# A change to a kernel

A Trainium2 kernel in raw Bass. Each change is traced through the code before it is run; then its result is given, and at the end why.

## The inputs

From the reference program:

~~~python
D_MODEL = 2048
BATCH = 1
SEQ = 512
DEPTH = 1
HEAD_DIM = 128
N_FOX_HEADS = 8
N_NSA_HEADS = 8
N_NSA_KV_HEADS = 2
NSA_GROUP = N_NSA_HEADS // N_NSA_KV_HEADS
FOX_WIDTH = N_FOX_HEADS * HEAD_DIM
NSA_WIDTH = N_NSA_HEADS * HEAD_DIM
NSA_KV_WIDTH = N_NSA_KV_HEADS * HEAD_DIM
MIX_WIDTH = FOX_WIDTH + NSA_WIDTH
N_BRANCH = 3
CMP_BLOCK = 32
CMP_STRIDE = 16
SEL_BLOCK = 64
N_SEL = 8
WINDOW = 512
Q_BLOCK = 128
N_BUCKETS = 32
MAX_DISTANCE = 128
D_FF = -(-(8 * D_MODEL) // (3 * 256)) * 256
N_MOD = 6
IN_SPLITS = (FOX_WIDTH, FOX_WIDTH, FOX_WIDTH, N_FOX_HEADS, NSA_WIDTH,
             N_BRANCH * NSA_KV_WIDTH, N_BRANCH * NSA_KV_WIDTH, N_BRANCH * N_NSA_HEADS)
IN_WIDTH = 3 * FOX_WIDTH + N_FOX_HEADS + NSA_WIDTH + 2 * N_BRANCH * NSA_KV_WIDTH + N_BRANCH * N_NSA_HEADS
SCALE = HEAD_DIM ** -0.5
EPS = 1e-6
NEG = -1e30
FORCE = 1e6
kernel_name = 'hymba_fox_nsa_adaln_block'
_drawn_inputs = setup_inputs
def setup_inputs(seed: int = 0) -> dict:
    key = jax.random.key(seed)
    ks = jax.random.split(key, 20)
    nrm = lambda k, shape, sc: jax.random.normal(k, shape, jnp.float32) * sc
    gain = lambda k, shape: 1.0 + 0.02 * jax.random.normal(k, shape, jnp.float32)
    return {
        'x': nrm(ks[0], (BATCH, SEQ, D_MODEL), 1.0),
        'c': nrm(ks[1], (BATCH, D_MODEL), 1.0),
        'ada_w': nrm(ks[2], (DEPTH, D_MODEL, N_MOD * D_MODEL), 0.02),
        'ada_b': nrm(ks[3], (DEPTH, N_MOD * D_MODEL), 0.02),
        'norm1_gain': gain(ks[4], (DEPTH, D_MODEL)),
        'norm2_gain': gain(ks[5], (DEPTH, D_MODEL)),
        'w_in': nrm(ks[6], (DEPTH, D_MODEL, IN_WIDTH), D_MODEL ** -0.5),
        'fox_f_bias': jax.random.uniform(ks[7], (DEPTH, N_FOX_HEADS), jnp.float32, 1.0, 4.0),
        'fox_q_gain': gain(ks[8], (DEPTH, HEAD_DIM)),
        'fox_k_gain': gain(ks[9], (DEPTH, HEAD_DIM)),
        'nsa_q_gain': gain(ks[10], (DEPTH, HEAD_DIM)),
        'nsa_k_gain': gain(ks[11], (DEPTH, N_BRANCH, HEAD_DIM)),
        'nsa_cmp_pos': nrm(ks[12], (DEPTH, 2, CMP_BLOCK, HEAD_DIM), 0.1),
        'nsa_cmp_w1': nrm(ks[13], (DEPTH, 2, CMP_BLOCK * HEAD_DIM, HEAD_DIM), (CMP_BLOCK * HEAD_DIM) ** -0.5),
        'nsa_cmp_w2': nrm(ks[14], (DEPTH, 2, HEAD_DIM, HEAD_DIM), HEAD_DIM ** -0.5),
        'rel_bias': nrm(ks[15], (N_BUCKETS, N_NSA_HEADS), 0.1),
        'mix_out_gain': gain(ks[16], (DEPTH, MIX_WIDTH)),
        'w_out': nrm(ks[17], (DEPTH, MIX_WIDTH, D_MODEL), MIX_WIDTH ** -0.5),
        'ffn_w_gate': nrm(ks[18], (DEPTH, D_MODEL, D_FF), D_MODEL ** -0.5),
        'ffn_w_up': nrm(jax.random.fold_in(ks[18], 1), (DEPTH, D_MODEL, D_FF), D_MODEL ** -0.5),
        'ffn_w_down': nrm(ks[19], (DEPTH, D_FF, D_MODEL), D_FF ** -0.5),
    }
def setup_inputs(seed=0):
    import zlib
    import numpy as np
    out = dict(_drawn_inputs(seed))
    spreads = {}
    factors = {'norm1_gain': 7.249,
     'norm2_gain': 4.745,
     'fox_q_gain': 8.0,
     'fox_k_gain': 8.0,
     'nsa_q_gain': 8.0,
     'nsa_k_gain': 8.0,
     'rel_bias': 6.188,
     'mix_out_gain': 5.473}
    for name, (base, spread) in spreads.items():
        noise = np.random.default_rng([zlib.crc32(name.encode()), seed]).standard_normal(out[name].shape)
        drawn = base * np.exp(spread * noise) if base else spread * noise
        out[name] = jnp.asarray(drawn.astype(out[name].dtype))
    for name, factor in factors.items():
        out[name] = (out[name] * factor).astype(out[name].dtype)
    return out
~~~

## The kernel

This version passes the check below. Parts that the changes do not touch are left out, as marked.

~~~python
from contextlib import ExitStack
import numpy as np
import concourse.bass as bass
from concourse import mybir
F32 = mybir.dt.float32
F32R = mybir.dt.float32r
BF16 = mybir.dt.bfloat16
ALU = mybir.AluOpType
ACT = mybir.ActivationFunctionType
AX = mybir.AxisListType
P = 128
S = 512
ST = S // P
# ... lines 14 to 49 left out
            slots = slots[2:]
        n = ADA_STEPS // 2
        for i, slot in enumerate(slots):
            plan[slot] = range(first + i * n // len(slots), first + (i + 1) * n // len(slots))
    return plan
def hybrid_layer(nc, A, out):
    with ExitStack() as ctx:
        base = (nc.sbuf_base + 63) // 64 * 64
        RH, RQ = base, base + 65536
        RW = RQ + 57344
        RX = RW + 32768
        RM = RX + 32768
        def at(name, shape, dt, offset):
            return nc.alloc_sbuf_tensor_at(name, shape, dt, offset=offset)
        def sem(name):
            return ctx.enter_context(nc.semaphore(name))
        hhi = at("hhi", [P, KT, S], F32R, RH)
        hlo = at("hlo", [P, KT, S], F32R, RH + 32768)
        xnat = at("xnat", [P, ST, D], F32, RH)
        xn = at("xn", [P, KT, S], F32, RH + 32768)
        sq_first = at("sq_first", [P, D], F32, RH + 32768)
        cmp_bias = at("cmp_bias", [NCMP, NH, S], F32, RH + 49152)
        rel = at("rel", [P, NH, S], F32, RH + 16384)
        rel_rev = at("rel_rev", [P, NH, S], F32, RW)
        w1 = [at(f"w1_{b}", [P, CB, P], F32, RH + 32768 * b) for b in range(2)]
        xt0 = at("xt0", [P, KT, S], F32, RQ + 16384)
        acc_first = at("acc_first", [P, 2, 2 * ACW], F32, RQ + 8192)
        partial = at("partial", [P, S], F32, RQ + 12288)
        wsmall_hi = at("wsmall_hi", [P, KT, NSMALL], F32R, RQ + 49152)
        wsmall_lo = at("wsmall_lo", [P, KT, NSMALL], F32R, RQ + 51200)
        wsmall = at("wsmall", [P, KT, NSMALL], F32, RQ + 53248)
        fl = at("fl", [NSMALL, S], F32, RQ + 53248)
        fl2 = at("fl2", [NSMALL, S], F32, RQ + 55296)
        fq = at("fq", [P, NH, S], F32, RQ)
        fk = at("fk", [P, NH, S], F32, RQ + 16384)
        fv = at("fv", [P, ST, 2 * CW], F32, RQ + 32768)
        nq = at("nq", [P, NH, S], F32, RQ + 16384)
        nk = at("nk", [P, NH, S], F32, RQ + 32768)
        nv = at("nv", [P, ST, CW], F32, RQ + 49152)
        silu_g = at("silu_g", [P, 4, S], F32, RQ)
        ghi = at("ghi", [P, 4, S], F32R, RQ + 8192)
        glo = at("glo", [P, 4, S], F32R, RQ + 16384)
        gfull = at("gfull", [P, 4, S], F32, RQ + 24576)
        ostage = at("ostage", [P, 2, ST, CW], F32, RQ + 32768)
        stage = at("stage", [P, NSTAGE, CK, CW], F32, RW)
        whi = at("whi", [P, NW, CK, CW], F32R, RW + 16384)
        wlo = at("wlo", [P, NW, CK, CW], F32R, RW + 24576)
        ada_first = [at(f"ada_first{b}", [P, 4, 2, ACW], F32, offset)
                     for b, offset in enumerate((RX, RX + 8192, RX + 16384, RQ))]
# ... lines 99 to 104 stand in the diff
        probc = at("probc", [P, ST, NCMP + 1], F32, RX + 26624)
        probcT = at("probcT", [NCMP, S], F32, RX + 27136)
        o_sq = at("o_sq", [P, S], F32, RX)
        ssn = at("ssn", [P, S], F32, RX + 2048)
        fa = at("fa", [NH, S], F32, RX + 28672)
        fb = at("fb", [NH, S], F32, RX + 30720)
        sel = at("sel", [72, NH, P], BF16, RQ + 49152)
        cumb = at("cumb", [72, S], BF16, RQ + 51200)
        cumt = at("cumt", [NH, S], BF16, RQ + 52224)
        unfold = at("unfold", [P, 2, CB, 2 * NCMP], F32, RX)
        xT = at("xT", [P, KT, S], F32, RX)
        acc = at("acc", [P, 2, D], F32, RM)
# ... lines 117 to 123 stand in the diff
            m += (size + 31) // 32 * 32
            return t
        par = small("par", [P, NPAR])
        adab = small("adab", [P, 96])
        mod = small("mod", [P, 6, KT])
        fbias = small("fbias", [NH, 1])
        cpos = small("cpos", [P, 2 * CB])
        silu_c = small("silu_c", [P, KT])
        t16 = small("t16", [P, KT])
        ident = small("ident", [P, P])
# ... lines 134 to 139 stand in the diff
        ssx = small("ssx", [P, ST])
        rx = small("rx", [P, ST])
        nmax = small("nmax", [P, ST])
        psum_row = small("psum_row", [P, ST])
        rinv = small("rinv", [P, ST])
        cmax = small("cmax", [P, ST])
        csum = small("csum", [P, ST])
        gate = small("gate", [P, ST, NSMALL])
        rowok = small("rowok", [P, ST])
        kc = small("kc", [P, 2, NCMP + 1])
        vc = small("vc", [NCMP, 2, P])
        ssf = small("ssf", [P, S])
        assert m <= nc.sbuf_usable_end, m - nc.sbuf_usable_end
        parn = at("parn", [NPAR, P], F32, RM)
        adabn = at("adabn", [96, P], F32, RM + 512)
        cposn = at("cposn", [2 * CB, P], F32, RM + 1024)
        relb = at("relb", [NBUCKET + 1, NH], F32, RM + 1536)
        onehot = at("onehot", [NBUCKET + 1, NREV + NFWD], F32, RM + 2048)
        line = at("line", [NH, NREV + NFWD], F32, RM + 2048 + 6656)
        diag = at("diag", [P, ST, P], F32, RX + 24576)
        w2 = at("w2", [P, 2, P], F32, RX + 29184)
        hid = at("hid", [P, 2, 2 * NCMP], F32, RX + 30208)
        hid2 = at("hid2", [P, 2, 2 * NCMP], F32, RX + 30720)
        PS = ctx.enter_context(nc.psum_tensor("PS", [P, 8, S], F32))
        xT_d = nc.dram_tensor("xT_d", [P, KT * S], F32, kind="Internal").ap()
        line_d = nc.dram_tensor("line_d", [NH, NREV + NFWD], F32, kind="Internal").ap()
        consts = sem("consts")
        par_in, lines_in, small_in = sem("par_in"), sem("lines_in"), sem("small_in")
        x_in = [sem(f"x_in{t}") for t in range(ST)]
        first_in = [sem(f"ada_first_in{b}") for b in range(4)]
        par_t, par_done, act_s, dve_s = sem("par_t"), sem("par_done"), sem("act_self"), sem("dve_self")
        exp_c = sem("exp_c")
        first_acc = sem("first_acc")
        line_pe, line_sb, line_out = sem("line_pe"), sem("line_sb"), sem("line_out")
        xt_pe, xt_sb, xt_out = sem("xt_pe"), sem("xt_sb"), sem("xt_out")
        rx_done, diag_done, rb_pe, xn_done = sem("rx_done"), sem("diag_done"), sem("rb_pe"), sem("xn_done")
        mod_pe, mod_ready, part_out, small_out = sem("mod_pe"), sem("mod_ready"), sem("part_out"), sem("small_out")
        h_full, h_hi, h_lo = sem("h_full"), sem("h_hi"), sem("h_lo")
        ws_hi, ws_lo, small_pe = sem("ws_hi"), sem("ws_lo"), sem("small_pe")
        gates_e, z_done, fexp, forget_ready, gates_ready, gates_pe, gates_nat = (sem(n) for n in (
            "gates_exp", "z_done", "forget_exp", "forget_ready", "gates_ready", "gates_pe", "gates_nat"))
        stage_in = [sem(f"stage_in{b}") for b in range(NSTAGE)]
        split_in = [sem(f"split_in{b}") for b in range(NSTAGE)]
# ... lines 183 to 190 stand in the diff
        s_pe, s_max, s_exp, p_done, t_pe, t_act, t_dve, o_pe, o_sb, o_ssq, ss_acc = (sem(n) for n in (
            "scores_pe", "scores_max", "scores_exp", "probs_done", "transposed_pe", "transposed_act",
            "transposed_dve", "out_pe", "out_sb", "out_squared", "squares_summed"))
        w1_in, w2_in = [sem(f"w1_in{i}") for i in range(8)], sem("w2_in")
        rel_in = [sem(f"rel_in{h}") for h in range(NH)]
        unf, hid_pe, hid_exp, hid_done, kcv_pe, kc_copied, kc_sq, kc_ss, kc_r, kc_ready, vc_ready = (
            sem(n) for n in ("unfolded", "hid_pe", "hid_exp", "hid_done", "kcv_pe",
                             "kc_copied", "kc_squared", "kc_ss", "kc_r", "kc_ready", "vc_ready"))
        sc_pe, sc_sub, sc_exp, pc_done, pct_pe, pct_sb = (sem(n) for n in (
            "cmp_scores", "cmp_shifted", "cmp_exp", "cmp_probs", "cmp_transposed", "cmp_transposed_sb"))
        pv_done, ry_ln, rh_ln, kc_ln = (sem(n) for n in ("pv_done", "ry_ln", "rh_ln", "kc_ln"))
        flip_pe, flip_sb, cmpb_in = sem("flip_pe"), sem("flip_sb"), sem("cmpb_in")
        mod2_pe, mod2_done = sem("mod2_pe"), sem("mod2_done")
        y_full, y_hi, y_lo = sem("y_full"), sem("y_hi"), sem("y_lo")
        ssy_pe, ry_done = sem("ssy_pe"), sem("ry_done")
        xT_in = [sem(f"xT_in{i}") for i in range(4)]
        x1_sq, x1_acc = sem("x1_sq"), sem("x1_acc")
        ssh_pe, rh_done, h2_t, h2_hi, h2_lo = sem("ssh_pe"), sem("rh_done"), sem("h2_t"), sem("h2_hi"), sem("h2_lo")
        g_hi, g_lo, pool_s = sem("g_hi"), sem("g_lo"), sem("pool_self")
        fin_pe, fin_sb, fin_last = sem("fin_pe"), sem("fin_sb"), sem("fin_last")
        out_sent = [sem(f"out_sent{b}") for b in range(2)]
        plan = ada_plan()
        w_in, w_o = A["w_in"][0], A["w_out"][0]
        w_in_t = w_in.rearrange("(k p) n -> p k n", p=P)
        ada_t = A["ada_w"][0].rearrange("(k p) n -> k p n", p=P)
        def group_cols(g):
            if g < 4:
                return [(C_FQ + CW * g, CW)]
            if g < 6:
                return [(C_FV + CW * (g - 4), CW)]
            if g < 8:
                return [(C_NQ + CW * (g - 6), CW)]
            if g == 8:
                return [(C_NK + 256, CW)]
            if g == 9:
                return [(C_NK, 256), (C_NV, 256)]
            return [(C_NV + 256, CW)]
        NATURAL = (4, 5, 10)
        NORMED = (0, 1, 2, 3, 6, 7, 8)
        def tile_of(g, t):
            if g < 2:
                return fq[:, 4 * g + t, :]
            if g < 4:
                return fk[:, 4 * (g - 2) + t, :]
            if g < 6:
                return fv[:, t, CW * (g - 4):CW * (g - 3)]
            if g < 8:
                return nq[:, 4 * (g - 6) + t, :]
            if g == 8:
                return nk[:, t, :]
# ... lines 241 to 246 left out
        def bank(g, t):
            return 4 * (g % 2) + t
        def uses(g):
            return 1 + g // 2
        def normed_before(g):
            return 4 * sum(x < g for x in NORMED)
# ... lines 253 to 408 left out
        def _(pe):
            mm, tr = nc.tensor.matmul, nc.tensor.transpose
# ... lines 411 to 427 left out
            for b in range(4):
                pe.wait_ge(xt_sb, 8 + b + 1)
                mm(PS[0:NH, b, 0:n], relb[:, :], onehot[:, n * b:n * (b + 1)], start=True, stop=True).then_inc(line_pe, 1)
            pe.wait_ge(diag_done, ST)
            pe.wait_ge(xt_sb, KT)
            for t in range(ST):
                last = mm(PS[:, 7, P * t:P * (t + 1)], ones[:, :], diag[:, t, :], start=True, stop=True)
            last.then_inc(rb_pe, 1)
            def columns_tile(b, slot, kk, t, k, start, stop, rhi=None, rlo=None):
# ... lines 437 to 439 left out
                mm(PS[:, b, :], whi[:, slot, kk, cols], rhi, start=start, stop=False)
                mm(PS[:, b, :], whi[:, slot, kk, cols], rlo, start=False, stop=False)
                return mm(PS[:, b, :], wlo[:, slot, kk, cols], rhi, start=False, stop=stop)
            def tokens_tile(b, slot, kk, t, k, start, stop):
                rows = slice(P * t, P * (t + 1))
                mm(PS[:, b, :], hhi[:, k, rows], whi[:, slot, kk, :], start=start, stop=False)
                mm(PS[:, b, :], hhi[:, k, rows], wlo[:, slot, kk, :], start=False, stop=False)
                return mm(PS[:, b, :], hlo[:, k, rows], whi[:, slot, kk, :], start=False, stop=stop)
            def first_groups():
                def shift_and_scale(j):
# ... lines 450 to 454 left out
                    for n in range(2 * CK):
                        for half in range(2):
                            last = mm(PS[:, 7, n:n + 1], acc_first[:, half, P * n:P * (n + 1)], ones[:, 0:1],
# ... lines 458 to 460 left out
                for j in range(GCH):
                    for g in range(2):
                        pe.wait_ge(w_lo, 2 * j + g + 1)
                        for t in range(4):
                            b = 4 * g + t
                            if j == 0 and b < 7:
                                pe.wait_ge(bank_free[b], 1)
                            if b == 7:
                                pe.wait_ge(mod_ready, min(j + 2, GCH))
                            alone = b == 7 and j < GCH - 1
                            if b == 7 and j == GCH - 1:
                                pe.wait_ge(part_out, GCH - 1)
                                mm(PS[:, 7, :], ident[:, :], partial[:, :], start=True, stop=False)
                            for kk in range(CK):
                                k = CK * j + kk
                                if b == 0:
                                    pe.wait_ge(h_lo, k + 1)
                                start = b != 7 and k == 0 or alone and kk == 0
                                last = columns_tile(b, g, kk, t, k, start, (kk == CK - 1) if alone else k == KT - 1)
                            if j == GCH - 1 and t < 3:
                                last.then_inc(tile_done, 1)
                        last.then_inc(w_used, 1)
                        if g == 0 and j < GCH - 1:
                            shift_and_scale(j + 1)
            def small_columns():
                pe.wait_ge(ws_lo, 1)
                pe.wait_ge(bank_free[7], uses(3))
                for k in range(KT):
                    mm(PS[0:NSMALL, 7, :], wsmall_hi[:, k, :], hhi[:, k, :], start=(k == 0), stop=False)
                    mm(PS[0:NSMALL, 7, :], wsmall_hi[:, k, :], hlo[:, k, :], start=False, stop=False)
                    last = mm(PS[0:NSMALL, 7, :], wsmall_lo[:, k, :], hhi[:, k, :], start=False, stop=(k == KT - 1))
                last.then_inc(small_pe, 1)
            def gemm(c, first_bank, free, tile, chunks=GCH, mid=None, mid_at=3, before=None, guard=None):
                for j in range(chunks):
                    pe.wait_ge(w_lo, c + j + 1)
                    for t in range(4):
                        if j == 0:
                            pe.wait_ge(bank_free[first_bank + t], free)
                            if t == 3 and guard is not None:
                                guard()
                        for kk in range(CK):
                            k = CK * j + kk
                            if before is not None and t == 0:
                                before(k)
                            last = tile(first_bank + t, j % NW, kk, t, k, k == 0, k == CK * chunks - 1)
                        if j == chunks - 1 and t < 3:
                            last.then_inc(tile_done, 1)
                    last.then_inc(w_used, 1)
                    if mid is not None and j == mid_at:
                        mid()
# ... lines 511 to 518 stand in the diff
                     guard=(lambda: pe.wait_ge(small_out, 1)) if g == 3 else None)
            def scores(u, q_of, k_of, bias=None):
                for i, t in enumerate(TS):
                    if u not in (0, UF):
                        pe.wait_ge(s_exp if u < UF else s_max, 4 * (u - 1) + (i + 1 if i < 2 else 4))
                    b, c0 = S_AT[t]
                    n = P * (t + 1)
                    o = PS[:, b, c0:c0 + n]
                    last = mm(o, q_of(t), k_of(n), start=True, stop=bias is None)
                    if bias is not None:
                        last = bias(o, t, n)
                    last.then_inc(s_pe, 1)
            def transposes(u):
                if u >= 1:
                    pe.wait_ge(t_act, 2 * u)
                    pe.wait_ge(t_dve, u)
                for i, t in enumerate(TS):
                    pe.wait_ge(p_done, 4 * u + i + 1)
                    for kb in range(t + 1):
                        b, c0 = T_AT[kb]
                        c0 += P * (t - kb)
                        c1 = parts(t)[0] + P * kb
                        last = tr(PS[:, b, c0:c0 + P], prob[u % 2][:, c1:c1 + P], ident[:, :])
                    last.then_inc(t_pe, 1)
            def values(u, v_of, start, stop):
                pe.wait_ge(t_act, 2 * (u + 1))
                pe.wait_ge(t_dve, u + 1)
                for kb in range(4):
                    n = S - P * kb
                    last = mm(PS[:, 6, P * kb:S], v_of(kb), probT[u % 2][:, T_SB[kb]:T_SB[kb] + n],
                              start=start and kb == 0, stop=stop and kb == 3)
                return last
            first_groups()
            squares(0)
            for g in range(2, 6):
                project_in(g)
                if g == 2:
                    small_columns()
            pe.wait_ge(sel_ready, 1)
            pe.wait_ge(forget_ready, 3)
            pe.wait_ge(gates_ready, 1)
            for b in range(8):
                pe.wait_ge(bank_free[b], uses(6 + b // 4))
            pe.wait_ge(norm_done, 16)
            for t in range(ST):
                last = tr(PS[:, 7, NSMALL * t:NSMALL * (t + 1)], fl2[:, P * t:P * (t + 1)],
                          ident[0:NSMALL, 0:NSMALL])
            last.then_inc(gates_pe, 1)
            def fox_scores(h):
                def bias(o, t, n):
                    mm(o, sel[:, h, :], cumb[:, 0:n], start=False, stop=False)
                    return mm(o[:, n - P:n], identb[:, :], maskb[:, :], start=False, stop=True)
                scores(h, lambda t: fq[:, h, P * t:P * (t + 1)], lambda n: fk[:, h, 0:n], bias)
            fox_scores(0)
            for h in range(NH + 1):
# ... lines 574 to 579 left out
                if h < NH:
# ... lines 581 to 583 left out
                    for n in range(4 * h, 4 * h + 4):
                        last = mm(PS[:, 7, 128 + n:129 + n], acc[:, n // KT, P * (n % KT):P * (n % KT + 1)],
                                  ones[:, 0:1], start=True, stop=True)
                    if h == NH - 1:
                        last.then_inc(mod2_pe, 1)
            def fox_mean():
# ... lines 590 to 592 left out
                mm(PS[:, 7, :], ones[:, :], ssf[:, :], start=True, stop=True).then_inc(ssy_pe, 1)
# ... lines 594 to 600 left out
            for h in range(NH):
# ... lines 602 to 604 left out
                mm(PS[:, 4 + h % 3, :], flip[:, :], rel_rev[:, h, :], start=True, stop=True).then_inc(flip_pe, 1)
# ... lines 606 to 609 left out
            def cmp_scores(h):
# ... lines 611 to 616 left out
                for n in range(4 * h, 4 * h + 4):
                    mm(PS[:, 7, 128 + n:129 + n], acc[:, n // KT, P * (n % KT):P * (n % KT + 1)],
                       ones[:, 0:1], start=True, stop=True)
                for t in range(ST):
                    o = PS[:, 7, NSMALL * t:NSMALL * t + NCMP]
                    mm(o, nq[:, h, P * t:P * (t + 1)], kc[:, h // 4, 0:NCMP], start=True, stop=False)
                    last = mm(o, cmp_bias[:, h, P * t:P * (t + 1)], flipc[:, :], start=False, stop=True)
                last.then_inc(sc_pe, 1)
            pe.wait_ge(norm_done, 28)
            nsa_scores(0, 0)
            pe.wait_ge(unf, 4)
            for b in range(2):
                for j in range(CB):
                    if j % 8 == 0:
                        pe.wait_ge(w1_in[4 * b + j // 8], 16)
                    last = mm(PS[:, 7, 64 * b:64 * b + 2 * NCMP], w1[b][:, j, :], unfold[:, b, j, :],
# ... lines 633 to 638 left out
            mm(PS[:, 6, 0:2 * NCMP], w2[:, 0, :], hid[:, 0, :], start=True, stop=True)
            for kv in range(2):
                last = mm(PS[0:NCMP, 6, 256 + P * kv:256 + P * (kv + 1)], hid[:, 1, NCMP * kv:NCMP * (kv + 1)],
                          w2[:, 1, :], start=True, stop=True)
            last.then_inc(kcv_pe, 1)
            def cmp_key_squares():
                pe.wait_ge(kc_sq, 1)
                pe.wait_ge(vc_ready, 1)
                mm(PS[:, 6, 64:64 + 2 * NCMP], ones[:, :], hid2[:, 0, :], start=True, stop=True).then_inc(kc_ss, 1)
            for step in range(2 * NH + 1):
# ... lines 649 to 652 left out
                if step >= 1:
# ... lines 654 to 659 left out
                    if win == 1:
                        pe.wait_ge(pct_sb, h + 1)
                        mm(PS[:, 6, :], vc[:, kv, :], probcT[:, :], start=False, stop=True).then_inc(o_pe, 1)
# ... lines 663 to 672 left out
            def nsa_mean():
                pe.wait_ge(ss_acc, 2 * NH)
                mm(PS[:, 0, :], ones[:, :], ssn[:, :], start=True, stop=True).then_inc(ssy_pe, 1)
            pe.wait_ge(o_sb, 2 * NH)
            for g in range(G_OUT, G_FF):
                if g == G_OUT + 1:
                    pe.wait_ge(ry_done, 2)
                gemm(GCH * g, bank(g, 0), uses(g), columns_tile,
# ... lines 681 to 684 left out
            mm(PS[:, 0, :], ones[:, :], ssf[:, :], start=True, stop=False)
            for t in range(4):
                pe.wait_ge(x1_sq, KT - 4 + t + 1)
                last = mm(PS[:, 0, :], ones[:, :], x1_sqt[:, t, :], start=False, stop=t == 3)
# ... lines 689 to 729 left out
                    if dg == 0:
                        pe.wait_ge(bank_free[b], final[1])
                    if dg in (1, 2):
                        pe.wait_ge(fin_sb, 4 * (dg - 1) + t + 1)
                    for d in range(4):
                        last = tr(PS[:, b, P * d:P * (d + 1)], xT[:, 4 * dg + d, P * t:P * (t + 1)], ident[:, :])
                    last.then_inc(fin_pe, 1)
            used0, used1 = uses(16) + 1 + 3 * n, uses(15) + 1 + 3 * n
            final = (used0 + 1, used1 + 1, used0 + 2, used0 + 3)
            down_group(last_c + GCH, 0, 0, used0, 4 * n)
            down_group(last_c + GCH, 1, 4, used1)
            down_group(last_c + GCH, 2, 0, used0 + 1)
            by_token(0, 4)
            down_group(last_c + GCH, 3, 0, used0 + 2, mid=lambda: by_token(1, 4))
            by_token(2, 4)
            by_token(3, 0)
        @block.scalar
        def _(act):
            f = nc.scalar.activation
            act.preload_act_table_set("natural_log_exp_and_others")
            act.wait_ge(consts, 1)
            for t in range(ST):
                act.wait_ge(x_in[t], 16)
                f(sq_first[:, :], xnat[:, t, :], ACT.Square, accum_out=ssx[:, t:t + 1]).then_inc(act_s, 1)
                act.wait_ge(act_s, t + 1)
            act.wait_ge(par_done, 3)
            f(t16[:, :], par[:, R_C:R_C + KT], ACT.Exp, scale=-1.0).then_inc(exp_c, 1)
            f(rx[:, :], ssx[:, :], ACT.Ln, bias=eps[:, :], scale=1.0 / D).then_inc(act_s, 1)
            act.wait_ge(act_s, ST + 1)
            f(rx[:, :], rx[:, :], ACT.Exp, scale=-0.5).then_inc(rx_done, 1)
            for k in range(KT):
                act.wait_ge(xt_pe, k + 1)
                f(xt0[:, k, :], PS[:, k % 8, :], ACT.Copy).then_inc(xt_sb, 1)
            for b in range(4):
                act.wait_ge(line_pe, b + 1)
                n = (NREV + NFWD) // 4
                f(line[:, n * b:n * (b + 1)], PS[0:NH, b, 0:n], ACT.Copy).then_inc(line_sb, 1)
            act.wait_ge(line_sb, 4)
            for b in range(7):
                act.sem_inc(bank_free[b], 1)
            def hi(c):
                if c // GCH == 9:
                    act.wait_ge(split_in[c % NSTAGE], 16 * (c % GCH // NSTAGE + 1))
                act.wait_ge(stage_in[c % NSTAGE], 16 * (c // NSTAGE + 1))
                if c >= NW:
                    act.wait_ge(w_used, c - NW + 1)
                f(whi[:, c % NW, :, :], stage[:, c % NSTAGE, :, :], ACT.Copy).then_inc(w_hi, 1)
            def hi_at(c, j):
                act.wait_ge(stage_in[j % NSTAGE], (c + j - j % NSTAGE) * 4 + 16)
                act.wait_ge(w_used, c + j - NW + 1)
# ... lines 780 to 787 stand in the diff
                    act.wait_ge(ss_pe, n)
                    if n > 4:
                        act.wait_ge(norm_done, n - 4)
                    b = bank(g, t)
                    f(rb[:, t, :], PS[:, b, :], ACT.Ln, bias=eps[:, :], scale=1.0 / P).then_inc(bank_free[b], 1)
                    act.wait_ge(bank_free[b], uses(g + 2))
                    f(rb[:, t, :], rb[:, t, :], ACT.Exp, scale=-0.5).then_inc(r_done, 1)
            def project_in(g):
                for j in range(2 if g in (2, 6) else 0, GCH):
                    hi(GCH * g + j)
                    if g - 1 in NORMED and j == 1:
                        square_tiles(g - 1)
                    if g == 3 and j == 1:
                        gates()
                    if g == 6 and j == 5:
                        mean_factor(1, 7, ssf, NH * P)
                    if g - 1 in NORMED and j == 5:
                        norm_factors(g - 1)
            for j in range(GCH):
                hi(2 * j)
                act.wait_ge(mod_ready, j + 1)
                for k in (2 * j, 2 * j + 1):
                    act.wait_ge(xn_done, k + 1)
                    if k >= 4:
                        act.wait_ge(h_lo, k - 3)
                    f(h1t[:, k % 4, :], xn[:, k, :], ACT.Identity, bias=mod[:, 0, k:k + 1],
                      scale=mod[:, 1, k:k + 1]).then_inc(h_full, 1)
                for k in (2 * j, 2 * j + 1):
                    act.wait_ge(h_full, k + 1)
                    f(hhi[:, k, :], h1t[:, k % 4, :], ACT.Copy).then_inc(h_hi, 1)
                hi(2 * j + 1)
            square_tiles(0)
            hi(2 * GCH)
            hi(2 * GCH + 1)
            norm_factors(0)
            square_tiles(1)
            act.wait_ge(small_in, 32)
            f(wsmall_hi[:, :, :], wsmall[:, :, :], ACT.Copy).then_inc(ws_hi, 1)
            def gates():
                act.wait_ge(small_pe, 1)
                f(fl2[:, :], PS[0:NSMALL, 7, :], ACT.Exp, scale=-1.0).then_inc(gates_e, 1)
                act.wait_ge(z_done, 1)
                f(fb[:, :], fb[:, :], ACT.Exp, scale=-1.0).then_inc(fexp, 1)
                act.wait_ge(fexp, 1)
                f(fb[:, :], fb[:, :], ACT.Ln, bias=ones[0:NH, 0:1]).then_inc(fexp, 1)
            for g in range(2, 6):
                project_in(g)
            def exp_tiles(u, tiles=range(ST)):
                for i in tiles:
                    t = TS[i]
# ... lines 838 to 854 left out
            def head_out(n, dst):
# ... lines 856 to 862 left out
                f(o_sq[:, :], PS[:, 6, :], ACT.Square).then_inc(o_sb, 1)
# ... lines 864 to 889 left out
            f(hid2[:, 0, :], PS[:, 6, 0:2 * NCMP], ACT.Square).then_inc(kc_sq, 1)
# ... lines 891 to 922 left out
            def square_x1(g):
                for t in range(4):
                    n = 4 * (g - G_OUT) + t
                    act.wait_ge(bank_free[bank(g, t)], uses(g + 2))
                    if n >= 4:
                        act.wait_ge(x1_acc, n - 3)
                    f(x1_sqt[:, t, :], xT[:, n, :], ACT.Square).then_inc(x1_sq, 1)
# ... lines 930 to 979 left out
        def _(dve):
            v = nc.vector
            own = [0]
            def then(ins):
                own[0] += 1
                ins.then_inc(dve_s, 1)
                dve.wait_ge(dve_s, own[0])
# ... lines 987 to 999 left out
            for t in range(ST):
                v.tensor_scalar(diag[:, t, :], ident[:, :], rx[:, t:t + 1], None, ALU.mult).then_inc(diag_done, 1)
            def lo(c):
                dve.wait_ge(w_hi, c + 1)
                v.tensor_tensor(wlo[:, c % NW, :, :], stage[:, c % NSTAGE, :, :], whi[:, c % NW, :, :].bitcast(F32),
                                ALU.subtract).then_inc(w_lo, 1)
            def h_low(k):
                dve.wait_ge(h_hi, k + 1)
                v.tensor_tensor(hlo[:, k, :], h1t[:, k % 4, :], hhi[:, k, :].bitcast(F32),
                                ALU.subtract).then_inc(h_lo, 1)
# ... lines 1010 to 1046 left out
            def lo_at(c, j):
                dve.wait_ge(w_hi, c + j + 1)
                v.tensor_tensor(wlo[:, j % NW, :, :], stage[:, j % NSTAGE, :, :], whi[:, j % NW, :, :].bitcast(F32),
                                ALU.subtract).then_inc(w_lo, 1)
# ... lines 1051 to 1061 left out
            def tiles_out(g):
                for t in range(4):
                    await_tile(dve, g, t)
                    if g in NORMED:
                        v.tensor_scalar(tile_of(g, t), PS[:, bank(g, t), :], gain_of(g, t), None,
                                        ALU.mult).then_inc(evac, 1)
                    else:
                        v.tensor_copy(tile_of(g, t), PS[:, bank(g, t), :]).then_inc(bank_free[bank(g, t)], 1)
            def normalise(g):
                for t in range(4):
                    dve.wait_ge(r_done, normed_before(g) + t + 1)
                    v.tensor_tensor(tile_of(g, t), tile_of(g, t), rb[:, t, :], ALU.mult).then_inc(norm_done, 1)
            def mixed(k, low):
# ... lines 1075 to 1080 left out
                else:
                    dve.wait_ge(y_hi, k + 1)
                    v.tensor_tensor(hlo[:, k, :], y, hhi[:, k, :].bitcast(F32), ALU.subtract).then_inc(y_lo, 1)
# ... lines 1084 to 1113 left out
            def forget_gates():
# ... lines 1115 to 1117 left out
                then(v.tensor_tensor(fa[:, :], fb[:, :], fa[:, :], ALU.subtract))
# ... lines 1119 to 1123 left out
                then(v.tensor_tensor(fa[:, :], fl[0:NH, :], cumb[0:NH, :], ALU.subtract))
                then(v.tensor_copy(cumt[:, :], fa[:, :]))
                v.tensor_copy(cumb[32:32 + NH, :], cumt[:, :]).then_inc(forget_ready, 1)
                then(v.tensor_tensor(fa[:, :], fa[:, :], cumt[:, :], ALU.subtract))
# ... lines 1128 to 1138 left out
            v.tensor_tensor(wsmall_lo[:, :, :], wsmall[:, :, :], wsmall_hi[:, :, :].bitcast(F32),
                            ALU.subtract).then_inc(ws_lo, 1)
# ... lines 1141 to 1222 left out
            def cmp_probs(h):
# ... lines 1224 to 1228 left out
                v.tensor_tensor(probc[:, :, 0:NCMP], s, cmax[:, :].unsqueeze(2).to_broadcast([P, ST, NCMP]),
                                ALU.subtract).then_inc(sc_sub, 1)
# ... lines 1231 to 1269 left out
            def x1_tiles(g):
                dve.wait_ge(xT_in[g - G_OUT], 16)
                for t in range(4):
                    n = 4 * (g - G_OUT) + t
                    await_tile(dve, g, t)
                    v.scalar_tensor_tensor(out=xT[:, n, :], in0=PS[:, bank(g, t), :], scalar=mod[:, 2, n:n + 1],
                                           in1=xT[:, n, :], op0=ALU.mult, op1=ALU.add).then_inc(bank_free[bank(g, t)], 1)
# ... lines 1277 to 1293 left out
            for k in range(KT + 1):
# ... lines 1295 to 1299 left out
                if k >= 1:
                    dve.wait_ge(h2_hi, k)
                    v.scalar_tensor_tensor(out=hlo[:, k - 1, :], in0=h2t[:, (k - 1) % 4, :], scalar=mod[:, 3, k - 1:k],
                                           in1=hhi[:, k - 1, :].bitcast(F32), op0=ALU.add,
                                           op1=ALU.subtract).then_inc(h2_lo, 1)
# ... lines 1305 to 1310 left out
            def low_of_g(i, tiles=range(4)):
                for t in tiles:
                    dve.wait_ge(g_hi, 4 * i + t + 1)
                    v.tensor_tensor(glo[:, t, :], gfull[:, t, :], ghi[:, t, :].bitcast(F32),
                                    ALU.subtract).then_inc(g_lo, 1)
            def down_out(dg, tiles, chunks, first=None):
                for t in range(4):
                    n = 4 * dg + t
                    await_ff(dve, t, tiles + 3 * dg, chunks + 2 * dg + 2)
                    b = (4 * (dg % 2) if first is None else first) + t
                    v.scalar_tensor_tensor(out=xT[:, n, :], in0=PS[:, b, :], scalar=mod[:, 5, n:n + 1],
                                           in1=xT[:, n, :], op0=ALU.mult, op1=ALU.add).then_inc(bank_free[b], 1)
            lo(c + GCH + 1)
            with dve.Fori(0, NFB - 1) as i:
                at_i = c + GCH + 3 * GCH * i
                for j in range(2, 3 * GCH + 2):
                    lo_at(at_i, j)
                    if j == GCH + 1:
                        silu_times_up(i, at_i)
                    if j == GCH + 3:
                        low_of_g(i)
                    if j > 2 * GCH + 2 and j % 2 == 1:
                        down_out((j - 2 * GCH - 3) // 2, 3 * (G_FF + 3) + 18 * i, at_i + 2 * GCH)
            n = NFB - 1
            at_n = c + GCH + 3 * GCH * n
            for j in range(2, GCH):
                lo(at_n + j)
            lo(at_n + GCH)
            for t in range(5):
                if t < 4:
                    silu_times_up(n, at_n, (t,))
                if t >= 1:
                    low_of_g(n, (t - 1,))
            lo(at_n + GCH + 1)
            for j in range(2, GCH + 2):
                if j < GCH:
                    lo(at_n + GCH + j)
                if j % 2 == 1:
                    dg = (j - 3) // 2
                    down_out(dg, 3 * (G_FF + 2) + 18 * n, at_n + GCH, (0, 4, 0, 0)[dg])
            dve.wait_ge(out_sent[1], 16 * ST)
            for t in (1, 3):
                dve.wait_ge(fin_pe, 12 + t + 1)
                v.tensor_copy(ostage[:, 1, t, :], PS[:, t, :]).then_inc(fin_last, 1)
        @block.gpsimd
        def _(pool):
            g = nc.gpsimd
            done = [0]
            def then(ins):
                done[0] += 1
                ins.then_inc(pool_s, 1)
                pool.wait_ge(pool_s, done[0])
            then(g.memset(ident[:, :], 0.0))
            then(g.affine_select(out=ident[:, :], in_=ident[:, :], pattern=[[-1, P]], compare_op=ALU.not_equal,
                                 fill=1.0, base=0, channel_multiplier=1))
            for f, n in ((flip, P), (flipc, NCMP)):
                then(g.memset(f[:, :], 0.0))
# ... lines 1368 to 1373 stand in the diff
            then(g.memset(maskb[:, :], 0.0))
            then(g.affine_select(out=maskb[:, :], in_=maskb[:, :], pattern=[[-1, P]], compare_op=ALU.is_ge,
                                 fill=NEG, base=0, channel_multiplier=1))
            then(g.memset(rowok[:, :], 1.0))
            g.affine_select(out=rowok[:, 0:1], in_=rowok[:, 0:1], pattern=[[0, 1]], compare_op=ALU.is_ge,
                            fill=0.0, base=-(CB - 1), channel_multiplier=1).then_inc(consts, 1)
            pool.wait_ge(bank_free[7], 1)
            for k in range(KT):
                pool.wait_ge(xt_sb, k + 1)
                g.tensor_tensor(xn[:, k, :], xt0[:, k, :], ssf[:, :], ALU.mult).then_inc(xn_done, 1)
                for c in ((k - 2,) if 2 <= k < KT - 1 else (k - 2, k - 1, k) if k == KT - 1 else ()):
# ... lines 1385 to 1390 stand in the diff
            for q in range(3):
                last = g.affine_select(out=sel[:, :, :], in_=sel[:, :, :], pattern=[[-1, NH], [0, P]],
                                       compare_op=ALU.not_equal, fill=1.0, base=-32 * q, channel_multiplier=1)
                if q < 2:
                    then(last)
            last.then_inc(sel_ready, 1)
            def sum_squares(n, dst):
                pool.wait_ge(o_sb, n + 1)
                if n % NH == 0:
                    g.tensor_copy(dst[:, :], o_sq[:, :]).then_inc(ss_acc, 1)
# ... lines 1401 to 1408 stand in the diff
                pool.wait_ge(y_hi, h + 1)
                g.tensor_tensor(hlo[:, h, :], fq[:, h, :], hhi[:, h, :].bitcast(F32), ALU.subtract).then_inc(y_lo, 1)
            sum_squares(2 * NH - 1, ssn)
_INS = ['x', 'c', 'ada_w', 'ada_b', 'norm1_gain', 'norm2_gain', 'w_in', 'fox_f_bias', 'fox_q_gain', 'fox_k_gain',
        'nsa_q_gain', 'nsa_k_gain', 'nsa_cmp_pos', 'nsa_cmp_w1', 'nsa_cmp_w2', 'rel_bias', 'mix_out_gain', 'w_out',
        'ffn_w_gate', 'ffn_w_up', 'ffn_w_down']
def bucket_onehot():
    d = np.concatenate([S - 1 - np.arange(NREV), np.arange(NFWD) - (S - 1)])
    exact = NBUCKET // 2
    n = np.maximum(d, 1).astype(np.float64)
    large = exact + (np.log(n / exact) / np.log(MAXDIST / exact) * (NBUCKET - exact)).astype(np.int64)
    b = np.where(d < exact, d, np.minimum(large, NBUCKET - 1))
    b = np.where(d < 0, NBUCKET, b)
    return (np.arange(NBUCKET + 1)[:, None] == b[None, :]).astype(np.float32)
def kernel(**inputs):
    import concourse.bacc as bacc
    from concourse.bass_utils import run_bass_kernel_spmd
    nc = bacc.Bacc("TRN2", target_bir_lowering=False, num_devices=1)
    arrays, aps = {}, {}
    given = {name: np.ascontiguousarray(inputs[name]) for name in _INS}
    given["bucket_onehot"] = bucket_onehot()
    for name, a in given.items():
        arrays[f"in_{name}"] = a
        aps[name] = nc.dram_tensor(f"in_{name}", a.shape, mybir.dt.from_np(a.dtype), kind="ExternalInput").ap()
    out = nc.dram_tensor("out_0", (1, S, D), F32, kind="ExternalOutput").ap()
    hybrid_layer(nc, aps, out)
    r = run_bass_kernel_spmd(nc, [arrays], core_ids=[0])
    return r.results[0]["out_0"]
~~~

## The check

Each version is built for the chip and then run in the instruction-level simulator with its race detector on. The run must end, and the outputs must be finite and agree with the reference within bounds. A version can fail by a data race, a semaphore race, a deadlock, NaN or inf, wrong values, a read of memory that it has not written, or a refusal by the build. The simulator fills memory that was never written with NaN and refuses most reads of bytes that still belong to an earlier tile.

## Change 1, to the kernel above

~~~diff
--- before.py
+++ after.py
@@ -99,6 +99,8 @@
         h1t = at("h1t", [P, 4, S], F32, RX + 24576)
         sq = at("sq", [P, 4, S], F32, RX)
         rb = at("rb", [P, 4, S], F32, RX + 8192)
+        sq_hi = at("sq_hi", [P, 4, S], F32R, RX + 8192)
+        sq_lo = at("sq_lo", [P, 4, S], F32R, RX)
         ada_ring = at("ada_ring", [P, 3, D // 2], F32, RX + 16384)
         prob = [at(f"prob{b}", [P, 1280], F32, offset) for b, offset in enumerate((RX + 16384, RX + 4096))]
         probT = [at(f"probT{b}", [P, 1280], F32, offset) for b, offset in enumerate((RX + 21504, RX + 9216))]
@@ -117,7 +119,7 @@
         m = RM + 16384
         def small(name, shape, dt=F32):
             nonlocal m
-            size = 4 if dt == F32 else 2
+            size = 2 if dt == BF16 else 4
             for n in shape[1:]:
                 size *= n
             t = at(name, shape, dt, m)
@@ -134,6 +136,7 @@
         flip = small("flip", [P, P])
         flipc = small("flipc", [NCMP, NCMP])
         ones = small("ones", [P, P])
+        ones_r = at("ones_r", [P, P], F32R, m - P * 4)
         identb = small("identb", [P, P], BF16)
         maskb = small("maskb", [P, P], BF16)
         eps = small("eps", [P, 1])
@@ -183,8 +186,8 @@
         w_hi, w_lo, w_used = sem("w_hi"), sem("w_lo"), sem("w_used")
         tile_done = sem("tile_done")
         bank_free = [sem(f"bank_free{b}") for b in range(8)]
-        evac, sq_done, ss_pe, ln_done, r_done, norm_done = (sem(n) for n in (
-            "evac", "sq_done", "ss_pe", "ln_done", "r_done", "norm_done"))
+        evac, sq_done, sq_split, ss_pe, ln_done, r_done, norm_done = (sem(n) for n in (
+            "evac", "sq_done", "sq_split", "ss_pe", "ln_done", "r_done", "norm_done"))
         ada_in = [sem(f"ada_in{b}") for b in range(3)]
         ada_acc = sem("ada_acc")
         sel_ready, ready_small = sem("sel_ready"), sem("ready_small")
@@ -511,8 +514,9 @@
             def squares(g):
                 for t in range(4):
                     n = normed_before(g) + t + 1
-                    pe.wait_ge(sq_done, n)
-                    mm(PS[:, bank(g, t), :], ones[:, :], sq[:, t, :], start=True, stop=True).then_inc(ss_pe, 1)
+                    pe.wait_ge(sq_split, n)
+                    mm(PS[:, bank(g, t), :], ones_r[:, :], sq_hi[:, t, :], start=True, stop=False)
+                    mm(PS[:, bank(g, t), :], ones_r[:, :], sq_lo[:, t, :], start=False, stop=True).then_inc(ss_pe, 1)
             def project_in(g):
                 mid = (lambda: squares(g - 1)) if g - 1 in NORMED and g != 6 else None
                 gemm(GCH * g, bank(g, 0), uses(g), tokens_tile if g in NATURAL else columns_tile, mid=mid,
@@ -780,8 +784,12 @@
                 f(whi[:, j % NW, :, :], stage[:, j % NSTAGE, :, :], ACT.Copy).then_inc(w_hi, 1)
             def square_tiles(g):
                 for t in range(4):
-                    act.wait_ge(evac, normed_before(g) + t + 1)
+                    n = normed_before(g) + t + 1
+                    act.wait_ge(evac, n)
+                    if n > 4:
+                        act.wait_ge(norm_done, n - 4)
                     f(sq[:, t, :], PS[:, bank(g, t), :], ACT.Square).then_inc(sq_done, 1)
+                    f(sq_hi[:, t, :], PS[:, bank(g, t), :], ACT.Square).then_inc(sq_done, 1)
             def norm_factors(g):
                 for t in range(4):
                     n = normed_before(g) + t + 1
@@ -1368,6 +1376,7 @@
                 then(g.affine_select(out=f[:, :], in_=f[:, :], pattern=[[1, n]], compare_op=ALU.not_equal,
                                      fill=1.0, base=1 - n, channel_multiplier=1))
             then(g.memset(ones[:, :], 1.0))
+            then(g.tensor_copy(ones_r[:, :], ones[:, :]))
             then(g.memset(eps[:, :], EPS))
             then(g.memset(relb[NBUCKET:NBUCKET + 1, :], NEG))
             then(g.tensor_copy(identb[:, :], ident[:, :]))
@@ -1385,6 +1394,14 @@
                     pool.wait_ge(w_hi, c + 1)
                     g.tensor_tensor(wlo[:, c % NW, :, :], stage[:, c % NSTAGE, :, :],
                                     whi[:, c % NW, :, :].bitcast(F32), ALU.subtract).then_inc(w_lo, 1)
+            def squares_low(group):
+                for t in range(4):
+                    n = normed_before(group) + t + 1
+                    pool.wait_ge(sq_done, 2 * n)
+                    g.tensor_tensor(sq_lo[:, t, :], sq[:, t, :], sq_hi[:, t, :].bitcast(F32),
+                                    ALU.subtract).then_inc(sq_split, 1)
+            squares_low(0)
+            squares_low(1)
             pool.wait_ge(small_pe, 1)
             then(g.memset(cumb[:, :], 0.0))
             then(g.memset(sel[:, :, :], 0.0))
@@ -1401,8 +1418,12 @@
                 else:
                     pool.wait_ge(ss_acc, n)
                     g.tensor_tensor(dst[:, :], dst[:, :], o_sq[:, :], ALU.add).then_inc(ss_acc, 1)
+            squares_low(2)
+            squares_low(3)
             for h in range(NH):
                 sum_squares(h, ssf)
+            for group in (6, 7, 8):
+                squares_low(group)
             for h in range(NH):
                 if h >= 1:
                     sum_squares(UF + h - 1, ssn)
~~~

### Trace

1. The hunks, in order.
- `sq_hi` (F32R, RX+8192) takes the bytes of `rb`. `sq_lo` (F32R, RX) takes the bytes of `sq`.
- `small` sizes only BF16 at 2 bytes.
- `ones_r` is placed at `m - P * 4`.
- Semaphore `sq_split` is added.
- `squares` waits on `sq_split` and issues two F32R matmuls per bank.
- `square_tiles` gains a `norm_done` wait and a second Square; `sq_done` rises by 2 per tile.
- Pool copies `ones` into `ones_r`.
- `squares_low` is defined on Pool, with calls for groups 0 and 1.
- It is called for 2, 3 before the fox sums and for 6, 7, 8 after them.

2. Addresses. After `small("ones", [P, P])`, size is 512 and already a multiple of 32, so `m - P * 4` is exactly the start of `ones`. The printed `small` calls use F32 or BF16, for which the new size rule gives 4 and 2 as before. No space is added. `sq_hi` is 4*512*4 = 8192 bytes, RX+8192 to RX+16384, ending where `ada_ring` begins.

3. Is `ones_r` written before it is read? Pool does `memset(ones)`, waits through `then`, copies in place, waits again, and only later increments `consts`. PE reaches `squares(0)` only through data that ACT produced after `act.wait_ge(consts, 1)`. The value 1.0 survives rounding, so F32 readers of `ones` still see 1.0.

4. Operand legality. Both matmul operands are F32R, as with `whi` and `hhi`. `sq_hi` is written by ACT with F32R output, `sq_lo` by Pool with F32R output, `ones_r` by a Pool copy. Pool touches only SBUF in `squares_low`, which matters because GpSimd has no PSUM access (the Trainium skill's PSUM page). The output is 512 fp32, one bank. The start flag stands on the first matmul and stop on the second, with nothing between them in that bank.

5. Values. `sq_hi` is the rounded square and `sq_lo` the residue, itself rounded. Their sum against exact ones loses far less than one product of rounded terms would. Both Squares read the same unchanged PSUM bank: PE overwrites bank(g,t) only after `sq_split` n, which needs `sq_done` 2n, hence both Squares complete.

6. Counts. Tile n leaves `sq_done` at 2n from ACT alone. Group 0 gives Pool waits 2, 4, 6, 8; group 3 (normed_before 12) gives 26 to 32; group 8 (24) gives 50 to 56. `sq_split` rises by one per tile, and PE waits 1..28. The Pool calls 0, 1, 2, 3, 6, 7, 8 match NORMED, the order in which ACT squares them.

7. Does Pool's in-place subtraction clash? It reads `sq[:, t]` and writes the same bytes elementwise, after 2n. ACT next writes `sq[:, t]` for tile n+4, after `norm_done` n. That follows `r_done` n, then ACT's wait on `ss_pe` n, then PE's second matmul, then `sq_split` n. The chain covers Pool's write and PE's read.

8. Does `sq_hi` overwrite a live `rb`? Tile 5 writes `sq_hi[:, 0]`, the bytes of `rb[:, 0]` for tile 1. DVE's `normalise` reads that row and increments `norm_done` to 1. The new line `act.wait_ge(norm_done, n - 4)` waits for 1. Tile 12 waits for 8, tile 28 for 24. In the other direction, the Ln that writes `rb[:, t]` waits `ss_pe` n, which is attached to the second matmul; matmuls complete in program order (the Trainium skill's TensorE page), so the `sq_hi` read is over too.

9. First use of RX+8192. `ada_first1` lies there. `sq_hi[:, 0]` waits `evac` 1, hence the end of tile 0, which needs `h_lo` 16 and so ACT's pass through `mod_ready` 8. The shift and scale sums from `ada_first` feed `mod_ready`. The DVE lines that read those buffers are left out, but the sums for all 8 steps precede that value.

10. Later uses. `prob[1]` (RX+4096 to 9216) and `probT[1]` (9216 to 14336) belong to attention. Fox begins after PE's `norm_done` 16, when the rows of group 3 are dead. Group 6 is squared only after `evac` 17, so after PE finished the fox values and a group 6 tile. `o_sq` at RX is covered as well: `mean_factor(1, 7, ssf, ...)` stands in ACT's `project_in(6)`, ahead of `square_tiles(6)`, and rests on the finished fox sums. `unfold` spans this region too; its writer is left out, so what orders it cannot be read here.

11. Can Pool block? It finishes `wlo` for c up to 15, then `squares_low(0)` and `(1)`. PE's `squares(1)` is the `mid` after j = 3 of group 2, and `small_columns` follows, so groups 0 and 1 must precede `small_pe`; they do. Pool then runs the `cumb` and `sel` work, with only self waits printed, and meets groups 2 and 3, needed by PE in gemms 3 and 4. The fox sums need `o_sb` 8, which rests only on PE work ahead of its group 6. Groups 6, 7, 8 are needed in gemms 7, 8, 9. The `y_hi` loop comes after: `hhi` holds h until group 10 ends.

12. Can ACT's new wait block? `square_tiles(2)` stands at j = 1 of `project_in(3)` and waits `norm_done` 5..8, whose factors were made at j = 5 of `project_in(2)`. DVE must normalise group 1 without first needing a later `w_hi`; three further ACT splits of group 2 lie between, and the exact DVE place is left out. Groups 6, 7, 8 have the same spacing or more.

13. The tight spot is `square_tiles(1)`. ACT runs `hi(16)`, `hi(17)`, `norm_factors(0)`, then waits `norm_done` 1..4 before `ws_hi` and `hi(18)`. Formerly that wait first arose in `norm_factors(1)` at j = 5 of group 2. If DVE ran `wsmall_lo` (needing `ws_hi`) or `lo(18)` before `normalise(0)`, the two would stop each other. PE is not part of it: `squares(0)` needs only Pool's group 0. The DVE body around `wsmall_lo` is left out, so its place cannot be read. ACT's order, with factors of group 0 directly before the squares of group 1 and the small weights after, fits a DVE that normalises group 0 before `wsmall_lo`. Open, not shown to fail.

14. Weighing. Every printed buffer handover closes, the counts match, and the operands are legal. The riskiest new access is the write of `sq_hi` over `rb`, closed by `act.wait_ge(norm_done, n - 4)`. The remaining risk is that this wait makes a cycle with hidden DVE order at group 1, which would be a deadlock. The forecast is that the version passes.

Verdict before the run: it passes the check (chance of passing: 73 in 100).

### Result

The version read memory that it had not written, or went out of bounds.

~~~text
RuntimeError: Attempt to read data for sbuf tensor ones_117 (id: 74) accessed memory that's potentially conflicting with
  - ones_r_118 (line 63, 
~~~

## Trying a fix

The message, cut after `(line 63, `, refuses a read through `ones_117` because its bytes potentially conflict with `ones_r_118`; 63 stands in the entry of `ones_r`. The line `ones_r = at("ones_r", [P, P], F32R, m - P * 4)` places a second tensor on the bytes of `ones`. Pool's memset fills `ones`, then its copy writes the same bytes as `ones_r`. They now belong to that tensor, yet PE and ACT still read `ones`, never written again. Equal values do not help. A repair needs one tensor for both dtypes. A bitcast view, as `whi` already has, adds no space; a separate 512-byte tensor might break the assert on `m`. Pairs `sq`/`sq_lo` and `rb`/`sq_hi` are rewritten under each name before each read.

~~~diff
--- before.py
+++ after.py
@@ -136,6 +136,6 @@
         flip = small("flip", [P, P])
         flipc = small("flipc", [NCMP, NCMP])
-        ones = small("ones", [P, P])
-        ones_r = at("ones_r", [P, P], F32R, m - P * 4)
+        ones_r = small("ones_r", [P, P], F32R)
+        ones = ones_r[:, :].bitcast(F32)
         identb = small("identb", [P, P], BF16)
         maskb = small("maskb", [P, P], BF16)
@@ -1372,10 +1372,10 @@
             then(g.affine_select(out=ident[:, :], in_=ident[:, :], pattern=[[-1, P]], compare_op=ALU.not_equal,
                                  fill=1.0, base=0, channel_multiplier=1))
+            then(g.memset(flip[:, :], 1.0))
+            then(g.tensor_copy(ones_r[:, :], flip[:, :]))
             for f, n in ((flip, P), (flipc, NCMP)):
                 then(g.memset(f[:, :], 0.0))
                 then(g.affine_select(out=f[:, :], in_=f[:, :], pattern=[[1, n]], compare_op=ALU.not_equal,
                                      fill=1.0, base=1 - n, channel_multiplier=1))
-            then(g.memset(ones[:, :], 1.0))
-            then(g.tensor_copy(ones_r[:, :], ones[:, :]))
             then(g.memset(eps[:, :], EPS))
             then(g.memset(relb[NBUCKET:NBUCKET + 1, :], NEG))
~~~

Every read of the ones goes to `ones_r`, whose only writer is the F32R copy, so no second owner remains. `flip` lends the value 1.0 before its own memset, with `then` waits between, and `m` is unchanged. New risks are a left-out use of `ones` that needs a tensor instead of a view, and F32 matmuls reading that view. The first fault may hide a deadlock at `square_tiles(1)` or a refusal of the in-place `sq_lo` write. Passing is somewhat more likely than not. Chance of passing: 64 in 100.

The patched version passed the check.

The run confirms that one allocation with a bitcast view passes. No run tested the edits apart, and the patched version was not run on a chip. The same bytes hold 1.0 before and after, so the patch only quiets the ownership check; it gives up no part of the change and no overlap. "never written again" and "whose only writer is the F32R copy" rest partly on left-out lines. "A repair needs one tensor for both dtypes" says too much: a separate tensor, if it fits, would also give each name its own bytes, but none was run. The feared deadlock and refusal of the in-place `sq_lo` write did not appear.

## Why change 1 failed

The rule, from the check's description and the message, is that for most reads bytes are read under the name that last wrote them. Before the change `ones` was, in the printed lines, the one name on its bytes.

On a chip the old bytes would be 1.0 under either name, with the writes waited for by `then`, so only the checker objects. Not run on a chip.

The trace in hindsight. Step 3 went wrong. It asked whether `ones_r` is written before it is read, found the order sound, and ended: "The value 1.0 survives rounding, so F32 readers of `ones` still see 1.0." That argues from values and assumes that the checker does too. It never asked which name last wrote the bytes before each F32 read of `ones`, although step 2 had shown that the two allocations coincide.

Step 14 repeated the error: it said that every printed buffer handover closes and named the write of `sq_hi` over `rb` as the riskiest new access, passing over `ones_r` over `ones`.

Step 12 also miscounted, without bearing on the failure: between `norm_factors(1)` at j = 5 of `project_in(2)` and `square_tiles(2)` at j = 1 of `project_in(3)` ACT makes four splits, two of group 2 and two of group 3, not three of group 2.

Step 13 left a possible deadlock open. The patched version keeps that wait and order, and its simulator run ended, so that suspicion did not come true there.

To carry over. When a change lays a second allocation over bytes that are still read under an old name, list every later read under the old name and ask which name wrote those bytes last; equal values do not satisfy this checker, whereas the patched version's single allocation with a bitcast view does.
